# A change to a kernel

A Trainium2 kernel in raw Bass. Each change is traced through the code before it is run; then its result is given, and at the end why.

## The inputs

From the reference program:

~~~python
D_MODEL = 1024
BATCH = 1
SEQ = 512
DEPTH = 2
HEAD_DIM = 64
N_HEADS = D_MODEL // HEAD_DIM
BRANCH_WIDTH = N_HEADS * HEAD_DIM
N_MIXERS = 2
DILATED_PAIRS = ((128, 1), (512, 4), (2048, 16))
N_DIL_GROUPS = len(DILATED_PAIRS)
T5_BUCKETS = 32
T5_MAX_DISTANCE = 1024
GRID_W = 64
NA_ROWS = 8
NA_COLS = 16
NA_COL_BLOCK = 16
NA_SLAB = NA_COL_BLOCK + NA_COLS
RMS_EPS = 1e-6
NEG_INF = -1e30
N_A_LAYERS = (DEPTH + N_MIXERS - 1) // N_MIXERS
N_B_LAYERS = DEPTH // N_MIXERS
A_IN_COLS = N_DIL_GROUPS * 3 * BRANCH_WIDTH + BRANCH_WIDTH
B_IN_COLS = 4 * BRANCH_WIDTH
DEPTH_2 = 1
RWKV_HEADS = 8
RWKV_HEAD_DIM = 64
RWKV_WIDTH = RWKV_HEADS * RWKV_HEAD_DIM
DECAY_LORA = 64
ICLR_LORA = 64
GN_EPS = 64e-5
ATT_HEADS = 8
ATT_HEAD_DIM = 64
ATT_WIDTH = ATT_HEADS * ATT_HEAD_DIM
KV_LATENT = 128
IDX_HEADS = 8
IDX_HEAD_DIM = 64
TOPK_MAX = 256
Q_BLOCK = 128
NUM_BUCKETS = 32
MAX_DISTANCE = 128
NORM_EPS = 1e-6
N_SHIFT = 3 * RWKV_WIDTH + DECAY_LORA + ICLR_LORA
def setup_inputs(seed=0):
    out = dict(first_inputs(seed))
    for name, value in second_inputs(seed + 1).items():
        if name != "x":
            out[name + "_2"] = value
    return out
def setup_inputs(seed=0):
    import zlib
    import numpy as np
    out = dict(_drawn_inputs(seed))
    spreads = {}
    factors = {'norm_gain': 8.0,
     'a_q_gain': 8.0,
     'a_k_gain': 8.0,
     't5_bias': 8.0,
     'b_q_gain': 8.0,
     'b_k_gain': 8.0,
     'b_rpb': 7.016,
     'ada_b_2': 5.012,
     'norm_g_2': 4.584,
     'w2_2': 7.31,
     'a0_2': 2.811,
     'k_k_2': 49.984,
     'k_a_2': 4.95,
     'lnx_g_2': 64.0,
     'lnx_b_2': 200.0,
     'kv_norm_g_2': 24.944,
     'w_uk_2': 3.067,
     'rel_bias_2': 42.914,
     'w0_2': 3.783}
    for name, (base, spread) in spreads.items():
        noise = np.random.default_rng([zlib.crc32(name.encode()), seed]).standard_normal(out[name].shape)
        drawn = base * np.exp(spread * noise) if base else spread * noise
        out[name] = __import__('jax').numpy.asarray(drawn.astype(out[name].dtype))
    for name, factor in factors.items():
        out[name] = (out[name] * factor).astype(out[name].dtype)
    return out
~~~

## The kernel

This version passes the check below. Parts that the changes do not touch are left out, as marked.

~~~python
from contextlib import ExitStack
import numpy as np
import concourse.bass as bass
from concourse import mybir
F32 = mybir.dt.float32
F32R = mybir.dt.float32r
ALU = mybir.AluOpType
ACT = mybir.ActivationFunctionType
P = 128
SEQ = 512
D = 1024
KT = D // P
HEADS = 16
HD = 64
PAIRS = HEADS // 2
EPS = 1e-6
MODS = 3 * KT
ADA_SLOTS = 3
BH = 3
NEG = -1e30
HUGE = 3e38
LN_EXP_SET = "natural_log_exp_and_others"
T5_BUCKETS = 32
REL = 256
# ... lines 25 to 32 left out
CH = 64
NCH = SEQ // CH
LEVELS = 6
CONST_COLS = {}
def shape_constants():
# ... lines 38 to 43 left out
    segs = []
    for blk, k0, n in ((0, 0, 256), (1, 0, 384), (3, 256, 256)):
# ... lines 46 to 63 left out
    for group in (general, parts):
        at = 0
# ... lines 66 to 69 left out
    def buckets_a(rel):
        half, exact = T5_BUCKETS // 2, T5_BUCKETS // 4
# ... lines 72 to 106 left out
    T.held = []
    nc.all_engine_barrier()
def col(tile, k):
    return tile[:, k:k + 1]
def stage_in(nc, T, I):
    with ExitStack() as ctx:
        sb = lambda n, s: ctx.enter_context(nc.sbuf_tensor(n, s, F32))
        sem = lambda n: T.sem(n)
# ... lines 115 to 134 left out
        at = {8 * REL: REL}
        with nc.Block() as block:
# ... lines 137 to 186 left out
            def _(act):
# ... lines 188 to 192 left out
                for i in range(2):
                    half = slice(i * D // 2, (i + 1) * D // 2)
# ... lines 195 to 210 left out
                nc.scalar.activation(T.rn[:, :], ps_ss[:, :], ACT.Ln, scale=1.0 / D, bias=T.eps[:, 0:1]).then_inc(s_ln, 1)
                act.wait_ge(s_ln, 1)
                nc.scalar.activation(T.rn[:, :], T.rn[:, :], ACT.Exp, scale=-0.5).then_inc(s_ln, 1)
# ... lines 214 to 224 left out
def add_square(nc, dve, T, sq, squared, added, k):
# ... lines 226 to 228 left out
    nc.vector.tensor_tensor(T.rn[:, :], T.rn[:, :], sq[:, k % 2, :], ALU.add).then_inc(added, 1)
def split_product(nc, out, lh, ll, rh, rl, first, last):
    nc.tensor.matmul(out, lh, rl, start=first, stop=False)
    nc.tensor.matmul(out, ll, rh, start=False, stop=False)
    return nc.tensor.matmul(out, lh, rh, start=False, stop=last)
def attention_layer(nc, T, I, L):
    G = L.groups
    NQK = 2 * G
    GATE = NQK
    UNITS = NQK + 1 + (2 if L.turn_v else 4)
    NR = NQK + (2 if L.turn_v else 1)
    VB = 0 if L.turn_v else G
    RING = L.ring
# ... lines 242 to 248 stand in the diff
    w_out = I[L.w_out][0].rearrange("(k p) n -> p k n", p=P)
    X, Y, HH, HL = L.x, L.y, T.HH, T.HL
    N_RING = NR * PAIRS + KT
    order = [("ring", n) for n in range(RING)]
    feed = {}
    for p in range(PAIRS):
        for u in range(UNITS):
# ... lines 256 to 265 left out
    place = {b: n for n, b in enumerate(order)}
    def wait_slot_free(eng, b):
        if b[0] == "v":
            if b[1]:
                eng.wait_ge(s_proj, UNITS * b[1])
        elif b[1] >= RING:
            p, u = divmod(b[1] - RING, NR)
            if p < PAIRS:
                eng.wait_ge(s_proj, UNITS * p + u + 1)
            else:
                eng.wait_ge(s_op, b[1] - RING - NR * PAIRS + 1)
    def slot_of(b):
        return RING + b[2] if b[0] == "v" else b[1] % RING
    def block_src(b):
        if b[0] == "v":
            c0 = L.w_cols(NR + b[2], b[1])
            return w_in[:, :, c0:c0 + P]
        p, i = divmod(b[1], NR)
        if p < PAIRS:
            return w_in[:, :, L.w_cols(i, p):L.w_cols(i, p) + P]
        m = b[1] - NR * PAIRS
        return w_out[:, :, m * P:(m + 1) * P]
    with ExitStack() as ctx:
        sb = lambda n, s: ctx.enter_context(nc.sbuf_tensor(f"{name}_{n}", s, F32))
        pb = lambda n, s: ctx.enter_context(nc.psum_tensor(f"{name}_{n}", s, F32))
        rb = lambda n, s: ctx.enter_context(nc.sbuf_tensor(f"{name}_{n}", s, F32R))
        sem = lambda n: T.sem(f"{name}_{n}")
        raw = sb("w_raw", [P, RAW, KT, P])
        wh, wl = rb("w_high", [P, RING + VB, KT, P]), rb("w_low", [P, RING + VB, KT, P])
        qk = sb("qk", [P, 2, NQK, SEQ])
        vt = sb("v", [P, 2, 4, VW])
        gate = sb("gate", [P, 2, SEQ])
        sq = sb("sq", [P, 2, SEQ])
        sqh, sql = rb("sq_high", [P, SEQ]), rb("sq_low", [P, SEQ])
        gtmp = sq[:, 0, :]
        rn = sb("rn", [P, SEQ])
# ... lines 302 to 309 stand in the diff
        total = sb("total", [P, 2])
        inv = sb("inv", [P, 2])
        if L.turn_v:
            vfm = sb("v_feature_major", [P, SEQ])
        if L.masked:
            raw_bias = sb("raw_bias", [P, BH, L.raw_cols])
# ... lines 316 to 318 left out
            ada_w = sb("ada_w", [P, ADA_SLOTS, D])
            ada_sum = sb("ada_sum", [P, 3, D])
            s_as = sem("ada_summed")
            cvec, cact, adab = sb("cvec", [P, KT]), sb("cact", [P, KT]), sb("adab", [P, MODS])
            ps_mod = pb("mod", [P, 512])
# ... lines 324 to 332 stand in the diff
        s_wh, s_wl = sem("w_high"), sem("w_low")
        s_hh, s_yh = sem("h_high"), sem("y_high")
        s_yl = sem("y_low")
        s_bias = [sem(f"bias{i}") for i in range(BH)]
        s_bm = sem("bias_masked")
        s_nsq, s_nss, s_nln, s_nr, s_ht, s_h = sem("nsq"), sem("nss"), sem("nln"), sem("nr"), sem("ht"), sem("h")
        s_g, s_acc = sem("gains_ready"), sem("squares_added")
        s_proj, s_pf = sem("projected"), sem("proj_free")
# ... lines 341 to 351 stand in the diff
        @block.sync
        def _(sp):
            def load(n):
# ... lines 355 to 357 left out
            with nc.allow_non_contiguous_dma(reason="per-feature gains, once"):
                for half in range(2):
                    for n, (src, gi) in enumerate(L.gain_src):
                        sp.dma_start(gains[half * HD:(half + 1) * HD, n:n + 1], src(gi)).then_inc(s_small, 16)
            if L.masked:
                sp.dma_start(T.band[:, :], I["k_band"]).then_inc(s_band, 16)
                with nc.allow_non_contiguous_dma(reason="per-feature vectors, once"):
                    for dst, src, k in ((cvec, I["c_2"][0], KT), (adab, I["ada_b_2"][0], MODS)):
# ... lines 366 to 370 left out
        def _(pe):
            def sum_squares(p, u):
                n = NQK * p + u
# ... lines 374 to 378 left out
            def project(p, u):
                n = UNITS * p + u
                if n >= 2:
                    pe.wait_ge(s_pf, n - 1)
                out = ps_proj[:, n % 2, :]
                if u < NR:
                    b = ("ring", NR * p + u)
                    pe.wait_ge(s_wl, place[b] + 1)
                    i = slot_of(b)
                    for k in range(KT):
                        if n == 0:
                            pe.wait_ge(s_h, k + 1)
                        mm = split_product(nc, out, wh[:, i, k, :], wl[:, i, k, :], HH[:, k, :], HL[:, k, :], k == 0,
                                           k == KT - 1)
                        if k == 3 and 1 <= u <= NQK:
                            sum_squares(p, u - 1)
                elif L.turn_v:
                    pe.wait_ge(s_pf, UNITS * p + NQK + 2)
                    for c in range(4):
                        mm = nc.tensor.transpose(out[:, c * P:(c + 1) * P], vfm[:, c * P:(c + 1) * P], T.ident)
                else:
                    c = u - GATE - 1
                    if c == 0:
                        pe.wait_ge(s_wl, place["v", p, G - 1] + 1)
                    cs = slice(c * P, (c + 1) * P)
                    for k in range(KT):
                        mm = split_product(nc, out[:, 0:VW].rearrange("p (g n) -> p g n", g=G),
# ... lines 406 to 457 stand in the diff
                if k == 0:
                    pe.wait_ge(s_wl, place[b] + 1)
                    if m == 0:
                        pe.wait_ge(s_pf, UNITS * PAIRS)
# ... lines 462 to 469 left out
            def early_out(k):
                for m in range(EARLY):
                    out_product(m, k)
            def modulate(n):
                if n == 0:
                    pe.wait_ge(s_as, MODS)
                mm = nc.tensor.matmul(ps_mod[:, n:n + 1], ada_sum[:, n // KT, n % KT * P:(n % KT + 1) * P],
                                      T.ones[:, 0:1], start=True, stop=True)
                if n == MODS - 1:
# ... lines 479 to 502 stand in the diff
                if m >= EARLY:
                    for k in range(KT):
                        out_product(m, k)
            pe.wait_ge(s_ln, NQK * PAIRS)
# ... lines 507 to 509 left out
        def _(act):
            nc.scalar.preload_act_table_set(LN_EXP_SET)
            def load_bias(head):
                act.dma_start((raw_bias if L.masked else bias)[:, head % BH, :], L.bias_ap(head))\
                    .then_inc(s_bias[head % BH], 16)
# ... lines 515 to 520 left out
            for k in range(KT):
                act.wait_ge(s_ht, k + 1)
                nc.scalar.activation(HH[:, k, :], logits[:, k % 2, 0:SEQ], ACT.Copy).then_inc(s_hh, 1)
# ... lines 524 to 527 left out
            for head in range(BH):
                load_bias(head)
            def inv_norm(p, u):
                n = NQK * p + u
                act.wait_ge(s_ss, n + 1)
                if n:
                    act.wait_ge(s_pf, UNITS * p + u if u else UNITS * (p - 1) + NQK)
                nc.scalar.activation(rn[:, :], ps_ss[:, :], ACT.Ln, scale=1.0 / HD, bias=T.eps[:, 0:1]).then_inc(s_ln, 1)
                act.wait_ge(s_ln, n + 1)
                nc.scalar.activation(rn[:, :], rn[:, :], ACT.Exp, scale=-0.5).then_inc(s_r, 1)
            def after_projection(p, u):
                act.wait_ge(s_proj, UNITS * p + u + 1)
                if u < NQK:
                    n = NQK * p + u
                    if n >= 2:
                        act.wait_ge(s_sql, n - 1)
                    if p and u == 0:
                        act.wait_ge(s_pf, UNITS * (p - 1) + GATE + 1)
                    nc.scalar.activation(sq[:, u % 2, :], ps_proj[:, (UNITS * p + u) % 2, :], ACT.Square).then_inc(s_sq, 1)
                    act.wait_ge(s_sq, n + 1)
                    if n:
                        act.wait_ge(s_ss, n)
                    nc.scalar.activation(sqh[:, :], sq[:, u % 2, :], ACT.Copy).then_inc(s_sqh, 1)
                if u == GATE:
                    if p:
                        act.wait_ge(s_pf, UNITS * (p - 1) + GATE + 1)
                    act.wait_ge(s_sql, NQK * p + NQK - 1)
# ... lines 555 to 583 stand in the diff
            if L.masked:
                act.wait_ge(s_cin, 32)
                nc.scalar.activation(cact[:, :], cvec[:, :], ACT.Exp, scale=-1.0).then_inc(s_ce, 1)
            for u in range(UNITS):
                if 1 <= u <= NQK:
                    inv_norm(0, u - 1)
                after_projection(0, u)
# ... lines 591 to 611 stand in the diff
                    split_high(order[first_free + m])
                act.wait_ge(s_xn, m + 1)
                if m == 0:
                    act.wait_ge(s_pf, UNITS * PAIRS)
# ... lines 616 to 619 left out
            nc.scalar.activation(T.rn[:, :], ps_ss[:, :], ACT.Ln, scale=1.0 / D, bias=T.eps[:, 0:1]).then_inc(s_nln, 1)
            act.wait_ge(s_nln, 1)
            nc.scalar.activation(T.rn[:, :], T.rn[:, :], ACT.Exp, scale=-0.5).then_inc(s_nr, 1)
        @block.gpsimd
        def _(pool):
# ... lines 625 to 629 left out
            def mask(head):
                pool.wait_ge(s_bias[head % BH], 16 * (head // BH + 1))
                if head >= BH:
                    q, h = divmod(head - BH, 2)
                    pool.wait_ge(s_l2, SLOTS * q + SLOTS - 1 + h)
                for c0, w, r0, m0 in L.mask_plan:
                    nc.gpsimd.tensor_tensor(bias[:, head % BH, c0:c0 + w], raw_bias[:, head % BH, r0:r0 + w],
                                            T.band[:, m0:m0 + w], ALU.add).then_inc(s_bm, 1)
# ... lines 638 to 665 left out
        def _(dve):
            def h_low(k):
                dve.wait_ge(s_hh, k + 1)
                nc.vector.tensor_tensor(HL[:, k, :], logits[:, k % 2, 0:SEQ], HH[:, k, :], ALU.subtract).then_inc(s_h, 1)
# ... lines 670 to 677 left out
            dve.wait_ge(s_small, 16 * 2 * NQK)
            for n in range(0, NQK, 2):
                nc.vector.tensor_scalar(col(gains, n), col(gains, n), HD ** -0.5, None, ALU.mult).then_inc(s_g, 1)
            dve.wait_ge(s_g, G)
            def take(p, u):
                n = UNITS * p + u
                src = ps_proj[:, n % 2, :]
                d = p % 2
                if u < NQK:
                    dve.wait_ge(s_r, NQK * p + u + 1)
                    if u % 2 == 0:
                        out = qk[:, d, u, :].rearrange("p (r j) -> p r j", j=P)[:, :, ::-1]
                        v = lambda x: x.rearrange("p (r j) -> p r j", j=P)
                        nc.vector.scalar_tensor_tensor(out=out, in0=v(src), scalar=col(gains, u), in1=v(rn[:, :]),
                                                       op0=ALU.mult, op1=ALU.mult).then_inc(s_pf, 1)
                    else:
                        nc.vector.scalar_tensor_tensor(out=qk[:, d, u, :], in0=src, scalar=col(gains, u), in1=rn[:, :],
                                                       op0=ALU.mult, op1=ALU.mult).then_inc(s_pf, 1)
                elif u == GATE:
                    dve.wait_ge(s_ge, p + 1)
                    nc.vector.tensor_scalar(gtmp, gtmp, 1.0, None, ALU.add).then_inc(s_gs, 1)
                    dve.wait_ge(s_gs, 2 * p + 1)
                    nc.vector.reciprocal(gtmp, gtmp).then_inc(s_gs, 1)
                    dve.wait_ge(s_gs, 2 * p + 2)
                    nc.vector.tensor_tensor(gate[:, d, :], src, gtmp, ALU.mult).then_inc(s_pf, 1)
                elif L.turn_v:
                    dve.wait_ge(s_proj, n + 1)
                    out = vfm[:, :] if u == GATE + 1 else vt[:, d, :, :].rearrange("p c n -> p (c n)")
                    nc.vector.tensor_copy(out, src).then_inc(s_pf, 1)
# ... lines 707 to 714 stand in the diff
                else:
                    dve.wait_ge(s_bias[head % BH], 16 * (head // BH + 1))
                dve.wait_ge(s_S, A + 1)
# ... lines 718 to 759 stand in the diff
                nc.vector.tensor_scalar(cact[:, :], cact[:, :], 1.0, None, ALU.add).then_inc(s_c, 1)
                dve.wait_ge(s_c, 1)
                nc.vector.reciprocal(cact[:, :], cact[:, :]).then_inc(s_c, 1)
                dve.wait_ge(s_c, 2)
# ... lines 764 to 789 stand in the diff
                        dve.wait_ge(s_c, 3)
                        nc.vector.tensor_scalar(into, rows, col(cact, 0), None, ALU.mult).then_inc(s_as, 1)
                    else:
                        dve.wait_ge(s_as, n - 2)
                        nc.vector.scalar_tensor_tensor(out=into, in0=rows, scalar=col(cact, n // 3), in1=into,
                                                       op0=ALU.mult, op1=ALU.add).then_inc(s_as, 1)
            if L.masked:
                dve.wait_ge(s_mod, 1)
                nc.vector.tensor_tensor(T.mod[:, :], ps_mod[:, 0:MODS], adab[:, :], ALU.add)
            for m in range(KT):
                dve.wait_ge(s_op, m + 1)
                out, i0, i1 = L.reorder(L.x_out[:, m, :], ps_proj[:, m % 2, :], X[:, m, :])
                nc.vector.tensor_tensor(out, i0, i1, ALU.add).then_inc(s_xn, 1)
# ... lines 803 to 805 left out
def layer_a(T, I):
    L = Space()
    L.name, L.index, L.groups = "a", 0, 3
# ... lines 809 to 815 stand in the diff
    L.gain_src = [((lambda g: I["a_q_gain"][0, g].rearrange("(d o) -> d o", o=1)) if t == 0 else
                   (lambda g: I["a_k_gain"][0, g].rearrange("(d o) -> d o", o=1)), g)
                  for g in range(3) for t in range(2)]
# ... lines 819 to 826 stand in the diff
    def reorder(out, psum, x):
        o = out.rearrange("p (j c r) -> p c r j", j=16, c=4, r=8)
        v = lambda a: a.rearrange("p (c r j) -> p c r j", c=4, r=8, j=16)
        return o, v(psum), v(x)
    L.reorder = reorder
    return L
def layer_b(T, I):
    L = Space()
    L.name, L.index, L.groups = "b", 1, 1
# ... lines 836 to 853 stand in the diff
                                  ap=[[8, 16], [B_Y * 8, 8], [1, 384]])
    def reorder(out, psum, x):
# ... lines 856 to 858 left out
    L.reorder = reorder
    return L
class Ring:
    def __init__(self, nc, T, name, tile, blocks):
# ... lines 863 to 865 left out
        for n, pieces in enumerate(blocks):
# ... lines 867 to 873 left out
    def at(self, n):
# ... lines 875 to 877 left out
C_COLS = dict(pr=0, pk=512, pv=1024, wdad=1536, za=1664, q=2176, ckv=2688, zb=2816, qi=3328, ki=3840, wi=3904,
# ... lines 879 to 883 left out
def modulated_projections(nc, T, I):
    X, HH, HL = T.X0, T.HH, T.HL
    with ExitStack() as ctx:
        sb = lambda n, s: ctx.enter_context(nc.sbuf_tensor(f"m_{n}", s, F32))
        pb = lambda n, s: ctx.enter_context(nc.psum_tensor(f"m_{n}", s, F32))
        sem = lambda n: T.sem(f"m_{n}")
# ... lines 890 to 913 left out
        for kind in ("ckv", "ki", "qi"):
            n = 4 if kind == "qi" else 1
            for j in range(n):
                plan.append((kind, TILE0[kind] + j))
                c0 = C_COLS[kind] + j * P
# ... lines 919 to 1040 left out
def sparse_attention(nc, T, I):
# ... lines 1042 to 1045 left out
    with ExitStack() as ctx:
        sb = lambda n, s: ctx.enter_context(nc.sbuf_tensor(f"s_{n}", s, F32))
        pb = lambda n, s: ctx.enter_context(nc.psum_tensor(f"s_{n}", s, F32))
        sem = lambda n: T.sem(f"s_{n}")
        wuk, wuv = sb("wuk", [P, 512]), sb("wuv", [P, 512])
        rb = lambda n, s: ctx.enter_context(nc.sbuf_tensor(f"s_{n}", s, F32R))
        kt, vt = sb("kt", [P, 4, SEQ]), sb("vt", [P, 4, 512])
# ... lines 1053 to 1058 left out
        now, before = sb("now", [P, 2, SEQ]), T.Y[:, 2:4, :]
# ... lines 1060 to 1062 left out
        logits, probs, pt = sb("logits", [P, 2, SEQ]), sb("probs", [P, 2, SEQ]), sb("pt", [P, 4, P])
        relu = probs
        peak, total, inv = sb("peak", [P, 2]), sb("total", [P, 2]), sb("inv", [P, 2])
        ytok = T.rn[:, 0:2 * P].rearrange("p (n t) -> p n t", t=P)
        ps_p = pb("proj", [P, 2, 512])
        ps_s = pb("scores", [P, 2, 512])
        ps_a = ps_s
        ps_pt = pb("turned", [P, 512])
        ps_o, ps_y = pb("o", [P, 512]), pb("y", [P, 512])
# ... lines 1072 to 1076 left out
        s_S, s_l, s_exp, s_T, s_pt, s_O, s_rc, s_o, s_YT, s_y = (
            sem(n) for n in ("scores", "logits", "probs", "turned", "pt", "o", "inv", "o_kept", "y_turned", "y_kept"))
# ... lines 1079 to 1095 left out
        def _(sp):
            def load(u):
                c0 = plan[u][2]
# ... lines 1099 to 1112 left out
        def _(pe):
# ... lines 1114 to 1139 left out
            for n, (i, h) in enumerate(index):
                w = (i + 1) * P
                hp = slice(h % 2 * HD, (h % 2 + 1) * HD)
# ... lines 1143 to 1150 left out
            for g in range(NUN + 4):
                if g < NUN:
                    i, h = units[g]
                    hp = slice(h % 2 * HD, (h % 2 + 1) * HD)
# ... lines 1155 to 1187 left out
        def _(act):
# ... lines 1189 to 1198 left out
            def take(u):
                kind, tile, _ = plan[u]
                src = ps_p[:, u % 2, :]
                act.wait_ge(s_proj, u + 1)
                if kind == "q":
                    v = lambda a: a.rearrange("p (r j) -> p r j", j=P)
                    nc.scalar.activation(v(T.tile(tile))[:, :, ::-1], v(src), ACT.Copy, scale=HD ** -0.5).then_inc(s_pt_k, 1)
                else:
                    n = u - 4
                    if n == 0:
                        act.wait_ge(s_onemu, 1)
                        act.wait_ge(s_zero, 1)
                    if n >= 2:
                        act.wait_ge(s_mix, n - 1)
                    nc.scalar.activation(now[:, n % 2, :], src, ACT.Copy, scale=col(one_mu, tile))
                    nc.scalar.activation(before[:, n % 2, 1:SEQ], src[:, 0:SEQ - 1], ACT.Copy,
                                         scale=col(mu, tile)).then_inc(s_pt_k, 1)
                if u + SPLIT < NU:
                    split_high(u + SPLIT)
# ... lines 1218 to 1227 left out
            for g in range(NUN + 1):
                if g < NUN:
# ... lines 1230 to 1234 left out
                    nc.scalar.activation(probs[:, g % 2, 0:w], logits[:, g % 2, 0:w], ACT.Exp, scale=-1.0,
                                         bias=col(peak, g % 2), accum_out=col(total, g % 2)).then_inc(s_exp, 1)
# ... lines 1237 to 1280 left out
        def _(dve):
# ... lines 1282 to 1335 left out
            at = 0
# ... lines 1337 to 1356 left out
def recurrent(nc, T, I):
# ... lines 1358 to 1361 left out
    STEPS = [("mt", "v"), ("nt", "v"), ("pq", "v"), ("at", "s"), ("bt", "s"), ("kt", "s"), ("vt", "s"), ("m0", "v")]
# ... lines 1363 to 1369 left out
    BANKS = 4
    with ExitStack() as ctx:
        sb = lambda n, s: ctx.enter_context(nc.sbuf_tensor(f"r_{n}", s, F32))
        pb = lambda n, s: ctx.enter_context(nc.psum_tensor(f"r_{n}", s, F32))
        sem = lambda n: T.sem(f"r_{n}")
        bd = {n: sb("bd_" + n, [P, NCH, P]) for n in ("a", "b", "k", "bh", "kh", "v")}
        mt, nt, X, XT, Z, vt = (sb(n, [P, NCH, P]) for n in ("mt", "nt", "x", "xt", "z", "vt"))
        qt = sb("qt", [P, NCH, CH])
        xat, gg, bt, kc = (sb(n, [P, 2, NCH, P]) for n in ("xat", "gg", "bt", "kc"))
        ptm = sb("pt", [P, 2, NCH, CH])
# ... lines 1380 to 1389 left out
        T.before, T.upto, T.pairs = part("before"), part("upto"), part("pairs")
        T.levels = part("levels").rearrange("p (n t) -> p n t", t=P)
# ... lines 1392 to 1437 left out
        def _(pe):
# ... lines 1439 to 1458 left out
            def matrices(p, i, half):
                name = STEPS[i][0]
                n = step_no(p, name, half)
                bank = ps_m[n % BANKS]
# ... lines 1463 to 1580 left out
        def _(pool):
# ... lines 1582 to 1602 left out
            def prepare(p):
                g = nc.gpsimd
                carry = lambda c: hkeep(p - 2, c) if p >= 2 else None
                ch = lambda x: x[:, :].rearrange("p (c n) -> p c n", n=CH)
# ... lines 1607 to 1662 left out
        def _(act):
# ... lines 1664 to 1699 left out
            def take(p, i, half):
                name, e = STEPS[i]
                if e != "s":
                    return
                n = step_no(p, name, half)
                bank = ps_m[n % BANKS]
                d, cs = p % 2, slice(4 * half, 4 * half + 4)
                act.wait_ge(s_m, n + 1)
                dst = {"at": xat, "bt": bt, "kt": kc, "nv": gg, "kv": kc, "gg": gg, "xa": xat}.get(name)
                if name == "at" and half == 0 and p >= 2:
                    act.wait_ge(s_ym, NCH * (p - 1))
                if name == "vt":
                    out, src = vt[:, cs, :], bank[:, :, :]
                elif name == "qv":
                    out, src = T.Y[:, p, 4 * half * CH:4 * (half + 1) * CH].rearrange("p (c n) -> p c n", n=CH), bank[:, :, 0:CH]
                else:
                    out, src = dst[:, d, cs, :], bank[:, :, :]
                nc.scalar.activation(out, src, ACT.Copy).then_inc(s_take["s"], 1)
# ... lines 1718 to 1728 left out
            for p in range(NP):
                act.wait_ge(s_gn, NP + p + 1)
                nc.scalar.activation(t[p][:, :], ps_m[p].rearrange("p a b -> p (a b)"), ACT.Ln, scale=1.0 / HD,
                                     bias=geps[:, 0:1]).then_inc(s_gs, 1)
# ... lines 1733 to 1735 left out
        def _(dve):
# ... lines 1737 to 1760 left out
            def take(p, i, half):
# ... lines 1762 to 1765 left out
                bank = ps_m[n % BANKS]
# ... lines 1767 to 1841 left out
def merge(nc, T, I, out):
    X, HH, HL, Y = T.X0, T.HH, T.HL, T.Y
    BANKS = 6
    SPLIT = 3
    with ExitStack() as ctx:
        sb = lambda n, s: ctx.enter_context(nc.sbuf_tensor(f"f_{n}", s, F32))
        pb = lambda n, s: ctx.enter_context(nc.psum_tensor(f"f_{n}", s, F32))
        sem = lambda n: T.sem(f"f_{n}")
# ... lines 1850 to 1864 left out
        s_proj, s_exp, s_step, s_take = sem("projected"), sem("exp"), sem("step"), sem("taken")
        s_y, s_m = sem("gated"), sem("merged")
# ... lines 1867 to 1869 left out
        s_sq, s_ss, s_ln, s_r, s_o, s_turn, s_tok = (
# ... lines 1871 to 1880 left out
        for j in range(8):
            c0 = (C_COLS["za"] + j * P) if j < 4 else (C_COLS["zb"] + (j - 4) * P)
# ... lines 1883 to 1909 left out
        def _(pe):
# ... lines 1911 to 1925 left out
            for n in range(8):
                r, half = n // 2, n % 2
# ... lines 1928 to 2052 left out
def build(nc, I, out):
# ... lines 2054 to 2056 left out
    with ExitStack() as ctx:
        sb = lambda n, s: ctx.enter_context(nc.sbuf_tensor(n, s, F32))
        T = Space()
        T.held = []
        def sem(name):
            T.held.append(nc.alloc_semaphore(name=name))
            return T.held[-1]
        T.sem = sem
        T.stored = nc.alloc_semaphore(name="stored")
        T.consts = sb("consts", [P, CONST_COLS["all"][1]])
        part = lambda n: T.consts[:, CONST_COLS[n][0]:CONST_COLS[n][0] + CONST_COLS[n][1]]
        T.ident, T.ones, T.pair_ones = part("ident"), part("ones"), part("pair_ones")
        T.X0, T.Y = sb("X0", [P, KT, SEQ]), sb("Y", [P, KT, SEQ])
        T.HH, T.HL = (ctx.enter_context(nc.sbuf_tensor(n, [P, KT, SEQ], F32R)) for n in ("h_high", "h_low"))
        T.pair_ones_r = ctx.enter_context(nc.sbuf_tensor("pair_ones_r", [P, P], F32R))[:, :]
        T.eps = sb("eps", [P, 1])
        T.norm_gain = sb("norm_gain", [P, 3, KT])
        T.rn = sb("rn", [P, SEQ])
        T.mod, T.wi = sb("mod", [P, MODS]), sb("wi", [P, 32])
        T.causal = part("causal")
# ... lines 2077 to 2099 left out
    arrays, I = {}, {}
# ... lines 2101 to 2103 left out
        I[name] = nc.dram_tensor(f"in_{name}_dram", a.shape, _mybir.dt.from_np(a.dtype), kind="ExternalInput").ap()
# ... lines 2105 to 2108 left out
~~~

## The check

Each version is built for the chip and then run in the instruction-level simulator with its race detector on. The run must end, and the outputs must be finite and agree with the reference within bounds. A version can fail by a data race, a semaphore race, a deadlock, NaN or inf, wrong values, a read of memory that it has not written, or a refusal by the build. The simulator fills memory that was never written with NaN and refuses most reads of bytes that still belong to an earlier tile.

## Change 1, to the kernel above

~~~diff
--- before.py
+++ after.py
@@ -242,7 +242,8 @@
     RAW = L.raw
     SLOTS = 8
     EARLY = 2
-    N_ATT = PAIRS * SLOTS
+    ROWS = 4
+    STEPS = PAIRS * ROWS
     VW = G * P
     name = L.name
     w_in = I[L.w_in][0].rearrange("(k p) n -> p k n", p=P)
@@ -302,8 +303,7 @@
         bias = sb("bias", [P, BH, L.bias_cols])
         logits = sb("logits", [P, 2, max(L.max_cols, SEQ)])
         probs = sb("probs", [P, 2, L.max_cols])
-        pt = sb("pt", [P, L.max_cols // P, P])
-        ytok = sb("ytok", [P, 2, P])
+        pt = sb("pt", [P, 2, L.max_cols // P, P])
         gains = sb("gains", [P, NQK])
         ngain = T.norm_gain[:, L.index, :]
         peak = sb("peak", [P, 4])
@@ -324,9 +324,8 @@
             s_cin, s_ce, s_c, s_mod = sem("c_in"), sem("c_exp"), sem("c_step"), sem("mod")
             s_ada = [sem(f"ada{i}") for i in range(ADA_SLOTS)]
         ps_proj = pb("proj", [P, 2, 512])
-        ps_s = pb("scores", [P, L.score_cols])
+        ps_s = pb("scores", [P, L.score_banks, 512])
         ps_pt = pb("turned", [P, 2, 512])
-        ps_o = pb("o", [P, 512])
         ps_ss = pb("ss", [P, 512])
         s_small = sem("gains_in")
         s_w = [sem(f"w{i}") for i in range(RAW)]
@@ -341,11 +340,12 @@
         s_sq, s_ss, s_ln, s_r = sem("squared"), sem("sum_sq"), sem("ln"), sem("r")
         s_sqh, s_sql = sem("sq_high"), sem("sq_low")
         s_ge, s_gs = sem("gate_exp"), sem("gate_step")
+        s_Sh = sem("shared_bank_half")
         s_S, s_l1, s_l2 = sem("scores_ready"), sem("peak_a"), sem("logits_ready")
         s_exp = sem("probs_ready")
         s_Ta, s_Tb, s_pa, s_pbk = sem("turned_a"), sem("turned_b"), sem("pt_a"), sem("pt_b")
-        s_O, s_rc, s_o = sem("o_ready"), sem("inv_ready"), sem("o_kept")
-        s_YT, s_y = sem("y_turned"), sem("y_kept")
+        s_O, s_rc, s_pn = sem("o_ready"), sem("inv_ready"), sem("probs_normal")
+        s_y = sem("y_kept")
         s_op, s_xn = sem("out_proj"), sem("x_new")
         in_slot = [[u for u in range(UNITS) if L.at[u] == s] for s in range(SLOTS)]
         block = ctx.enter_context(nc.Block())
@@ -406,52 +406,57 @@
                                            HH[:, k, cs], HL[:, k, cs], wh[:, RING:, k, :], wl[:, RING:, k, :], k == 0,
                                            k == KT - 1)
                 mm.then_inc(s_proj, 1)
-            def scores(p, a):
-                A, r, h, d = SLOTS * p + a, a // 2, a % 2, p % 2
-                if a == 0:
+            def scores(t):
+                p, r = divmod(t, ROWS)
+                if r == 0:
                     pe.wait_ge(s_pf, UNITS * p + NQK)
-                if A:
-                    pe.wait_ge(s_l2, A)
-                hp = slice(h * HD, (h + 1) * HD)
-                for c0, kt, k0, w in L.score_plan[r]:
-                    mm = nc.tensor.matmul(ps_s[:, c0:c0 + w], qk[hp, d, 2 * kt, r * P:(r + 1) * P],
-                                          qk[hp, d, 2 * kt + 1, k0:k0 + w], start=True, stop=True)
-                mm.then_inc(s_S, 1)
-            def turn(p, a):
-                A, r = SLOTS * p + a, a // 2
-                pe.wait_ge(s_exp, A + 1)
+                if t:
+                    pe.wait_ge(s_l2, 2 * t)
+                shared = [n for n, piece in enumerate(L.score_plan[r]) if piece[1] == 2]
+                for n, (h, bank, c0, kt, k0, w, final) in enumerate(L.score_plan[r]):
+                    hp = slice(h * HD, (h + 1) * HD)
+                    if shared and n == shared[2]:
+                        pe.wait_ge(s_Sh, t + 1)
+                    mm = nc.tensor.matmul(ps_s[:, bank, c0:c0 + w], qk[hp, p % 2, 2 * kt, r * P:(r + 1) * P],
+                                          qk[hp, p % 2, 2 * kt + 1, k0:k0 + w], start=True, stop=True)
+                    if final:
+                        mm.then_inc(s_S, 1)
+                    if shared and n == shared[1]:
+                        mm.then_inc(s_Sh, 1)
+            def turn(t, h):
+                A, r = 2 * t + h, t % ROWS
+                pe.wait_ge(s_pn, A + 1)
                 n = len(L.chunks[r])
-                if A:
+                if t:
+                    pe.wait_ge(s_y, t)
+                if L.bank_per_head:
+                    if t:
+                        pe.wait_ge(s_pbk if h else s_pa, t)
+                elif A:
                     pe.wait_ge(s_pa, A)
                     pe.wait_ge(s_pbk, A)
-                split = (n + 1) // 2
-                for c in range(split):
-                    mm = nc.tensor.transpose(ps_pt[:, 0, c * P:(c + 1) * P], probs[:, A % 2, c * P:(c + 1) * P], T.ident)
-                mm.then_inc(s_Ta, 1)
-                for c in range(split, n):
-                    mm = nc.tensor.transpose(ps_pt[:, 1, (c - split) * P:(c - split + 1) * P],
-                                             probs[:, A % 2, c * P:(c + 1) * P], T.ident)
-                mm.then_inc(s_Tb, 1)
-            def apply_v(p, a):
-                A, r, h, d = SLOTS * p + a, a // 2, a % 2, p % 2
-                if a == 0:
+                for c in range(n):
+                    bank, c0 = L.turn_at(h, c)
+                    mm = nc.tensor.transpose(ps_pt[:, bank, c0:c0 + P], probs[:, h, c * P:(c + 1) * P], T.ident)
+                    if c == L.act_chunks(h, n) - 1:
+                        mm.then_inc(s_Ta, 1)
+                    elif c == n - 1:
+                        mm.then_inc(s_Tb, 1)
+            def apply_v(t):
+                p, r = divmod(t, ROWS)
+                if r == 0:
                     pe.wait_ge(s_pf, UNITS * (p + 1))
-                pe.wait_ge(s_pa, A + 1)
-                pe.wait_ge(s_pbk, A + 1)
-                if A:
-                    pe.wait_ge(s_o, A)
-                if A >= 3:
-                    pe.wait_ge(s_y, (A - 1) // 2)
+                kept = t + 1 if L.bank_per_head else 2 * t + 2
+                pe.wait_ge(s_pa, kept)
+                pe.wait_ge(s_pbk, kept)
+                bank, c0 = L.o_at(t)
                 ch = L.chunks[r]
                 for c, (vtile, vg) in enumerate(ch):
-                    mm = nc.tensor.matmul(ps_o[:, 0:HD], pt[:, c, :],
-                                          vt[:, d, vtile, vg * P + h * HD:vg * P + (h + 1) * HD],
-                                          start=(c == 0), stop=(c == len(ch) - 1))
+                    for h in range(2):
+                        mm = nc.tensor.matmul(ps_pt[h * HD:(h + 1) * HD, bank, c0:c0 + P],
+                                              vt[:, p % 2, vtile, vg * P + h * HD:vg * P + (h + 1) * HD], pt[:, h, c, :],
+                                              start=(c == 0), stop=(c == len(ch) - 1))
                 mm.then_inc(s_O, 1)
-            def turn_y(p, r):
-                n = 4 * p + r
-                pe.wait_ge(s_o, min(2 * n + 3, N_ATT))
-                nc.tensor.transpose(ps_o[:, P:2 * P], ytok[:, r % 2, :], T.ident).then_inc(s_YT, 1)
             def out_product(m, k):
                 b = ("ring", NR * PAIRS + m)
                 i = slot_of(b)
@@ -479,24 +484,25 @@
                     mm.then_inc(s_mod, 1)
             for u in range(UNITS):
                 project(0, u)
-            for g in range(N_ATT + 4):
-                if g < N_ATT:
-                    scores(g // SLOTS, g % SLOTS)
-                if 1 <= g <= N_ATT:
-                    turn((g - 1) // SLOTS, (g - 1) % SLOTS)
-                if 2 <= g <= N_ATT + 1:
-                    apply_v((g - 2) // SLOTS, (g - 2) % SLOTS)
-                if g < N_ATT - SLOTS:
-                    for u in in_slot[g % SLOTS]:
-                        project(g // SLOTS + 1, u)
-                elif g < N_ATT:
-                    if L.masked:
-                        for n in range(3 * (g % SLOTS), 3 * (g % SLOTS) + 3):
-                            modulate(n)
-                    if g % SLOTS >= 2:
-                        early_out(g % SLOTS - 2)
-                if g >= 4 and g % 2 == 0 and (g - 4) // 2 < 4 * PAIRS:
-                    turn_y((g - 4) // 8, (g - 4) // 2 % 4)
+            for t in range(STEPS + 1):
+                p, r = divmod(t, ROWS)
+                if t < STEPS:
+                    scores(t)
+                for half in range(2):
+                    slot = 2 * r + half
+                    if t:
+                        turn(t - 1, half)
+                    if p < PAIRS - 1:
+                        for u in in_slot[slot]:
+                            project(p + 1, u)
+                    elif t < STEPS:
+                        if L.masked:
+                            for n in range(3 * slot, 3 * slot + 3):
+                                modulate(n)
+                        if slot >= 2:
+                            early_out(slot - 2)
+                if t:
+                    apply_v(t - 1)
             for k in range(KT - 2, KT):
                 early_out(k)
             for m in range(KT):
@@ -555,29 +561,33 @@
                     nc.scalar.activation(gtmp, ps_proj[:, (UNITS * p + u) % 2, :], ACT.Exp, scale=-1.0).then_inc(s_ge, 1)
                 for b in feed[p, u]:
                     split_high(b)
-            def exps(p, a):
-                A = SLOTS * p + a
-                n = sum(w for _, _, _, w in L.score_plan[a // 2])
+            def exps(t, h):
+                A, p, r = 2 * t + h, t // ROWS, t % ROWS
+                n = P * len(L.chunks[r])
                 act.wait_ge(s_l2, A + 1)
-                if A >= 2:
+                if t and L.bank_per_head:
+                    act.wait_ge(s_Tb if h else s_Ta, t)
+                elif t:
                     act.wait_ge(s_Tb, A - 1)
-                    act.wait_ge(s_rc, A - 1)
-                nc.scalar.activation(probs[:, A % 2, 0:n], logits[:, A % 2, 0:n], ACT.Exp, scale=-1.0,
-                                     bias=col(peak, 2 * (A % 2) + 1), accum_out=col(total, A % 2)).then_inc(s_exp, 1)
-                if a >= SLOTS - 2 and 2 * p + a % 2 + BH < HEADS:
-                    load_bias(2 * p + a % 2 + BH)
+                nc.scalar.activation(probs[:, h, 0:n], logits[:, h, 0:n], ACT.Exp, scale=-1.0,
+                                     bias=col(peak, 2 * h + 1), accum_out=col(total, h)).then_inc(s_exp, 1)
+                if r == ROWS - 1 and 2 * p + h + BH < HEADS:
+                    load_bias(2 * p + h + BH)
             def y_high(k):
                 act.wait_ge(s_y, 4 * (k + 1))
                 if k == 0:
                     act.wait_ge(s_proj, UNITS * PAIRS)
                 nc.scalar.activation(HH[:, k, :], Y[:, k, :], ACT.Copy).then_inc(s_yh, 1)
-            def keep_pt(p, a):
-                A = SLOTS * p + a
-                split = (len(L.chunks[a // 2]) + 1) // 2
-                act.wait_ge(s_Ta, A + 1)
-                if A:
-                    act.wait_ge(s_O, A)
-                nc.scalar.activation(pt[:, 0:split, :], ps_pt[:, 0, 0:split * P].rearrange("p (c n) -> p c n", n=P),
+            def keep_pt(t, h):
+                A = 2 * t + h
+                n = L.act_chunks(h, len(L.chunks[t % ROWS]))
+                if n == 0:
+                    return
+                bank, c0 = L.turn_at(h, 0)
+                act.wait_ge(s_Ta, t + 1 if L.bank_per_head else A + 1)
+                if t:
+                    act.wait_ge(s_O, t)
+                nc.scalar.activation(pt[:, h, 0:n, :], ps_pt[:, bank, c0:c0 + n * P].rearrange("p (c n) -> p c n", n=P),
                                      ACT.Copy).then_inc(s_pa, 1)
             def load_ada(n):
                 act.dma_start(ada_w[:, n % ADA_SLOTS, :], ada[:, n // 3, n % 3, :]).then_inc(s_ada[n % ADA_SLOTS], 16)
@@ -591,21 +601,24 @@
             if L.masked:
                 for n in range(ADA_SLOTS):
                     load_ada(n)
-            for g in range(N_ATT + 4):
-                if g < N_ATT:
-                    exps(g // SLOTS, g % SLOTS)
-                if 1 <= g <= N_ATT:
-                    keep_pt((g - 1) // SLOTS, (g - 1) % SLOTS)
-                if g < N_ATT - SLOTS:
-                    for u in in_slot[g % SLOTS]:
-                        if 1 <= u <= NQK:
-                            inv_norm(g // SLOTS + 1, u - 1)
-                        after_projection(g // SLOTS + 1, u)
-                if N_ATT - SLOTS <= g < N_ATT - 1:
-                    y_high(g - N_ATT + SLOTS)
-                if L.masked and g % 2 == 0 and g and ADA_SLOTS + g // 2 - 1 < MODS:
-                    act.wait_ge(s_as, g // 2)
-                    load_ada(ADA_SLOTS + g // 2 - 1)
+            for t in range(STEPS + 1):
+                p, r = divmod(t, ROWS)
+                for half in range(2):
+                    slot = 2 * r + half
+                    if t:
+                        keep_pt(t - 1, half)
+                    if t < STEPS:
+                        exps(t, half)
+                    if p < PAIRS - 1:
+                        for u in in_slot[slot]:
+                            if 1 <= u <= NQK:
+                                inv_norm(p + 1, u - 1)
+                            after_projection(p + 1, u)
+                    elif t < STEPS and slot < KT - 1:
+                        y_high(slot)
+                if L.masked and t and ADA_SLOTS + t - 1 < MODS:
+                    act.wait_ge(s_as, t)
+                    load_ada(ADA_SLOTS + t - 1)
             y_high(KT - 1)
             for m in range(KT):
                 if first_free + m < len(order):
@@ -707,8 +720,8 @@
                 else:
                     dve.wait_ge(s_proj, n + 1)
                     nc.vector.tensor_copy(vt[:, d, u - GATE - 1, :], src[:, 0:VW]).then_inc(s_pf, 1)
-            def soft_peak(p, a):
-                A, r, h, d = SLOTS * p + a, a // 2, a % 2, p % 2
+            def soft_peak(t, h):
+                A, p, r = 2 * t + h, t // ROWS, t % ROWS
                 head = 2 * p + h
                 if L.masked:
                     dve.wait_ge(s_bm, 3 * (head + 1))
@@ -718,42 +731,39 @@
                 if A >= 2:
                     dve.wait_ge(s_exp, A - 1)
                 segs = L.bias_plan[r]
-                last = col(peak, 2 * (A % 2) + 1)
-                for n, (c0, w, b0) in enumerate(segs):
+                first, last = col(peak, 2 * h), col(peak, 2 * h + 1)
+                for n, (banks, c0, w, l0, b0) in enumerate(segs):
                     final = n == len(segs) - 1
                     if n:
                         dve.wait_ge(s_l1, A + 1)
                     nc.vector.tensor_tensor_reduce(
-                        logits[:, A % 2, c0:c0 + w], ps_s[:, c0:c0 + w], bias[:, head % BH, b0:b0 + w], -1.0,
-                        HUGE if n == 0 else col(peak, 2 * (A % 2)), ALU.add, ALU.min,
-                        last if final else col(peak, 2 * (A % 2))).then_inc(s_l2 if final else s_l1, 1)
-            def invert(p, a):
-                A = SLOTS * p + a
+                        logits[:, h, l0:l0 + w], ps_s[:, banks[h], c0[h]:c0[h] + w], bias[:, head % BH, b0:b0 + w], -1.0,
+                        HUGE if n == 0 else first, ALU.add, ALU.min,
+                        last if final else first).then_inc(s_l2 if final else s_l1, 1)
+            def normal(t, h):
+                A = 2 * t + h
+                n = P * len(L.chunks[t % ROWS])
                 dve.wait_ge(s_exp, A + 1)
-                if A >= 2:
-                    dve.wait_ge(s_o, A - 1)
-                nc.vector.reciprocal(col(inv, A % 2), col(total, A % 2)).then_inc(s_rc, 1)
-            def keep_pt(p, a):
-                A = SLOTS * p + a
-                n = len(L.chunks[a // 2])
-                split = (n + 1) // 2
-                dve.wait_ge(s_Tb, A + 1)
-                if A:
-                    dve.wait_ge(s_O, A)
-                nc.vector.tensor_copy(pt[:, split:n, :], ps_pt[:, 1, 0:(n - split) * P].rearrange("p (c n) -> p c n", n=P))\
-                    .then_inc(s_pbk, 1)
-            def keep_o(p, a):
-                A, r, h = SLOTS * p + a, a // 2, a % 2
-                dve.wait_ge(s_O, A + 1)
+                nc.vector.reciprocal(col(inv, h), col(total, h)).then_inc(s_rc, 1)
                 dve.wait_ge(s_rc, A + 1)
-                if A >= 4:
-                    dve.wait_ge(s_YT, (A - 2) // 2)
-                nc.vector.tensor_scalar(ytok[:, r % 2, h * HD:(h + 1) * HD], ps_o[:, 0:HD], col(inv, A % 2), None,
-                                        ALU.mult).then_inc(s_o, 1)
-            def keep_y(p, r):
-                n = 4 * p + r
-                dve.wait_ge(s_YT, n + 1)
-                nc.vector.tensor_tensor(Y[:, p, r * P:(r + 1) * P][:, ::-1], ps_o[:, P:2 * P],
+                nc.vector.tensor_scalar(probs[:, h, 0:n], probs[:, h, 0:n], col(inv, h), None, ALU.mult).then_inc(s_pn, 1)
+            def keep_pt(t, h):
+                A = 2 * t + h
+                n = len(L.chunks[t % ROWS])
+                n0 = L.act_chunks(h, n)
+                if n0 == n:
+                    return
+                bank, c0 = L.turn_at(h, n0)
+                dve.wait_ge(s_Tb, t + 1 if L.bank_per_head else A + 1)
+                if t:
+                    dve.wait_ge(s_O, t)
+                nc.vector.tensor_copy(pt[:, h, n0:n, :],
+                                      ps_pt[:, bank, c0:c0 + (n - n0) * P].rearrange("p (c n) -> p c n", n=P)).then_inc(s_pbk, 1)
+            def keep_y(t):
+                p, r = divmod(t, ROWS)
+                bank, c0 = L.o_at(t)
+                dve.wait_ge(s_O, t + 1)
+                nc.vector.tensor_tensor(Y[:, p, r * P:(r + 1) * P][:, ::-1], ps_pt[:, bank, c0:c0 + P],
                                         gate[:, p % 2, r * P:(r + 1) * P][:, ::-1], ALU.mult).then_inc(s_y, 1)
             if L.masked:
                 dve.wait_ge(s_ce, 1)
@@ -764,26 +774,28 @@
                 nc.vector.tensor_tensor(cact[:, :], cact[:, :], cvec[:, :], ALU.mult).then_inc(s_c, 1)
             for u in range(UNITS):
                 take(0, u)
-            for g in range(N_ATT + 4):
-                if g < N_ATT:
-                    soft_peak(g // SLOTS, g % SLOTS)
-                if 1 <= g <= N_ATT:
-                    invert((g - 1) // SLOTS, (g - 1) % SLOTS)
-                    keep_pt((g - 1) // SLOTS, (g - 1) % SLOTS)
-                if 2 <= g <= N_ATT + 1:
-                    keep_o((g - 2) // SLOTS, (g - 2) % SLOTS)
-                if g < N_ATT - SLOTS:
-                    for u in in_slot[g % SLOTS]:
-                        if u and not (L.turn_v and u == UNITS - 1):
-                            take(g // SLOTS + 1, u - 1)
-                        if L.turn_v and u == UNITS - 2:
-                            take(g // SLOTS + 1, u)
-                    if g % SLOTS == SLOTS - 1:
-                        take(g // SLOTS + 1, UNITS - 1)
-                if g >= 4 and g % 2 == 0 and (g - 4) // 2 < 4 * PAIRS:
-                    keep_y((g - 4) // 8, (g - 4) // 2 % 4)
-                if L.masked and g % 2 == 1 and g // 2 < MODS:
-                    n = g // 2
+            for t in range(STEPS + 1):
+                p, r = divmod(t, ROWS)
+                if t < STEPS:
+                    soft_peak(t, 0)
+                    soft_peak(t, 1)
+                for half in range(2):
+                    if t:
+                        keep_pt(t - 1, half)
+                    if p < PAIRS - 1:
+                        for u in in_slot[2 * r + half]:
+                            if u and not (L.turn_v and u == UNITS - 1):
+                                take(p + 1, u - 1)
+                            if L.turn_v and u == UNITS - 2:
+                                take(p + 1, u)
+                    if t < STEPS:
+                        normal(t, half)
+                if p < PAIRS - 1 and r == ROWS - 1:
+                    take(p + 1, UNITS - 1)
+                if t:
+                    keep_y(t - 1)
+                if L.masked and t < MODS:
+                    n = t
                     dve.wait_ge(s_ada[n % ADA_SLOTS], 16 * (n // ADA_SLOTS + 1))
                     rows, into = ada_w[:, n % ADA_SLOTS, :], ada_sum[:, n % 3, :]
                     if n < 3:
@@ -809,7 +821,7 @@
     L.w_in, L.w_out = "a_w_in", "a_w_out"
     L.x, L.y, L.x_out = T.X0, T.Y, T.Y
     L.ring, L.raw, L.v_after, L.turn_v = 3, 2, [1, 3, 5], False
-    L.score_cols = 1024
+    L.score_banks, L.bank_per_head = 3, False
     width = HEADS * HD
     L.w_cols = lambda i, p: ((i // 2 * 3 + i % 2) * width if i < 6 else 9 * width if i == 6
                              else ((i - 7) * 3 + 2) * width) + p * P
@@ -819,8 +831,13 @@
     L.at = [0, 0, 1, 2, 3, 3, 4, 5, 6, 6, 7]
     L.masked = False
     L.bias_cols, L.max_cols = A_BIAS, 768
-    L.score_plan = [[(0, 0, 0, 512), (512, 1, r * P, P), (640, 2, r * P, P)] for r in range(4)]
-    L.bias_plan = [[(0, 512, (3 - r) * P), (512, 256, 7 * P)] for r in range(4)]
+    L.score_plan = [[(0, 0, 0, 0, 0, 256, False), (1, 2, 256, 1, r * P, P, False), (1, 2, 384, 2, r * P, P, False),
+                     (0, 0, 256, 0, 256, 256, False), (1, 1, 0, 0, 0, 256, False), (0, 2, 0, 1, r * P, P, False),
+                     (0, 2, P, 2, r * P, P, True), (1, 1, 256, 0, 256, 256, True)] for r in range(4)]
+    L.bias_plan = [[((0, 1), (0, 0), 512, 0, (3 - r) * P), ((2, 2), (0, 256), 256, 512, 7 * P)] for r in range(4)]
+    L.act_chunks = lambda h, n: 4
+    L.turn_at = lambda h, c: (c // 4, c % 4 * P)
+    L.o_at = lambda t: (1, 256 + t % 2 * P)
     L.chunks = [[(c, 0) for c in range(4)] + [(r, 1), (r, 2)] for r in range(4)]
     L.bias_ap = lambda h: bass.AP(tensor=I["scr_a"].tensor, offset=h * A_ROWS * REL,
                                   ap=[[1, P], [REL, A_ROWS], [1, P]])
@@ -836,18 +853,22 @@
     L.w_in, L.w_out = "b_w_in", "b_w_out"
     L.x, L.y, L.x_out = T.Y, T.X0, T.X0
     L.ring, L.raw, L.v_after, L.turn_v = 3, 3, [], True
-    L.score_cols = 512
+    L.score_banks, L.bank_per_head = 2, True
     width = HEADS * HD
     L.w_cols = lambda i, p: (0, 1, 3, 2)[i] * width + p * P
     L.gain_src = [(lambda g: I["b_q_gain"][0].rearrange("(d o) -> d o", o=1), 0),
                   (lambda g: I["b_k_gain"][0].rearrange("(d o) -> d o", o=1), 0)]
-    L.at = [0, 1, 2, 4, 6]
+    L.at = [0, 2, 4, 6, 7]
     L.masked = True
     L.bias_cols, L.raw_cols, L.max_cols = B_MASK, 384, 384
     spans = [(0, 256), (0, 384), (P, 384), (256, 256)]
     seg0 = [0, 256, 256, 640]
-    L.score_plan = [[(0, 0, k0, w)] for k0, w in spans]
-    L.bias_plan = [[(0, w, s0)] for (k0, w), s0 in zip(spans, seg0)]
+    L.score_plan = [[(h, h, n * P, 0, k0 + n * P, P, n == w // P - 1) for n in range(w // P) for h in range(2)]
+                    for k0, w in spans]
+    L.bias_plan = [[((0, 1), (0, 0), w, 0, s0)] for (k0, w), s0 in zip(spans, seg0)]
+    L.act_chunks = lambda h, n: 0 if h else n
+    L.turn_at = lambda h, c: (h, c * P)
+    L.o_at = lambda t: (t % 2, 384)
     L.chunks = [[(k0 // P + c, 0) for c in range(w // P)] for k0, w in spans]
     L.mask_plan = [(0, 256, P, 0), (256, 384, 0, 256), (640, 256, 0, 640)]
     L.bias_ap = lambda h: bass.AP(tensor=I["scr_b"].tensor, offset=h * 8 * B_Y * 8,
~~~

### Trace

1. The hunks, in order.
- Constants: `ROWS = 4`, `STEPS = 32` replace `N_ATT`.
- `pt` gains a head axis; `ytok` and `ps_o` go; `ps_s` becomes `[P, score_banks, 512]`.
- Semaphores: `s_Sh`, `s_pn` are new; `s_o`, `s_YT` go.
- TensorE: `scores(t)` covers both heads; `turn` waits `s_pn`; `apply_v` writes `ps_pt` by partition half; `turn_y` goes; new loop.
- ScalarE: `exps`, `keep_pt`, loop; `exps` loses its `s_rc` wait.
- VectorE: `soft_peak` by bank, `normal` scales `probs` in place, `keep_y` reads `ps_pt`; loop.
- Plans for layers a and b; layer b `L.at = [0, 2, 4, 6, 7]`.

2. Space and shapes. Layer a PSUM: proj 2, scores 3, turned 2, ss 1, so 8 banks. Layer b: 2+2+2+1+mod 1 = 8. `pt` in layer a grows 3072 bytes, `ytok` frees 1024; the SBUF total cannot be formed. `apply_v` takes a `[128, 64]` stationary operand and writes 64 partitions from 0 or 64, 128 fp32 columns. `normal` reads SBUF with a `[P, 1]` scalar.

3. Row tiles in `scores`, layer a. Head 0 operands start at partition 0, head 1 at 64: different row tiles. The Trainium skill, page "PSUM — Partial Sum Buffer", says writes from different row tiles into one bank need synchronisation. Bank 2 pieces are n = 1, 2 (h=1) and 5, 6 (h=0), so `shared = [1, 2, 5, 6]`. Piece 2 increments `s_Sh`; piece 5 waits `s_Sh >= t + 1`. The next step's piece 1 follows `pe.wait_ge(s_l2, 2 * t)`. Bank 0 has only h=0, bank 1 only h=1. In layer b bank equals head and `shared` is empty.

4. Does a score write meet a VectorE read in one bank? Layer a: piece 6 gives `s_S = 2t+1`, after which `soft_peak(t, 0)` reads bank 0 and bank 2 columns 0:256; only piece 7, in bank 1, is still running. Piece 7 gives `2t+2`. Layer b: head 0's final piece precedes head 1's final piece, which writes bank 1 while VectorE reads bank 0. The bias segments map bank 2 columns 0:256 to h=0 and 256:512 to h=1, as written. The chained `first` scalar waits `s_l1 >= A + 1`, one increment per head.

5. `turn` and the two `keep_pt`, layer a (n = 6, `act_chunks` 4). Chunks 0..3 fill bank 0, chunk 3 increments `s_Ta`; chunks 4, 5 fill bank 1 columns 0:256, chunk 5 increments `s_Tb`. ScalarE reads bank 0, VectorE bank 1. `turn(0, 1)` (A=1) waits `s_pa >= 1`, `s_pbk >= 1`; `turn(31, 1)` waits 63 of each. Layer b: h=0 goes to bank 0 with `s_Ta` at c = n-1; for h=1 `act_chunks - 1 = -1` never matches, so `s_Tb` fires at c = n-1. One increment each per step, matching waits of `t + 1`.

6. `apply_v` and `keep_y`. Layer a waits `s_pa`, `s_pbk >= 2t+2`, then writes bank 1 columns 256:384 or 384:512. Layer b waits `t + 1` and writes column 384:512 of bank `t % 2`, past the at most 384 turned columns. The two open groups share a bank but lie in quadrants 0-1 and 2-3; the same PSUM page says such groups are independent. `keep_y` waits `s_O >= t + 1`; the next `turn` waits `s_y >= t` before writing either bank. `pt` is rewritten behind `s_O >= t`. The output is features by reversed queries, the layout the removed `turn_y` produced, and normalising before the transpose gives the same product.

7. `probs`, `total`, `inv` without `s_rc`, `s_o`. Layer a: `exps` (A ≥ 2) waits `s_Tb >= A - 1`, which is `turn` A-2, same head; that turn waited `s_pn >= A - 1`, which followed both reads in `normal`. Layer b: `s_Ta` or `s_Tb >= t` does the same. The reciprocal rewrites `inv` after `s_exp >= A + 1`, which lies behind that chain. `logits` and `peak` keep `s_exp >= A - 1`.

8. Double buffers of the projections. `take(p+1, ·)` writes `qk[d]`, last read by `scores(4p-1)`; it follows `soft_peak(4p, ·)` on VectorE, whose `s_S` wait covers a later matmul, and matmuls end in order (the Trainium skill, "TensorE: Matmul & The Clock Gate"). `gate[d]` was last read by `keep_y(4p-1)` at the end of t=4p. Layer a: gate is u=6, taken when u=7 is at slot 5 (t=4p+2), behind `s_ge`, hence `s_proj`, hence `turn(4p, ·)` with `s_y >= 4p`. Layer b: gate is taken at slot 6. `vt` writes come at slots 6-7, after `apply_v(4p-1)` on TensorE.

9. Cycle search, layer a, `in_slot` = {0:[0,1], 1:[2], 2:[3], 3:[4,5], 4:[6], 5:[7], 6:[8,9], 7:[10]}. At slot 0, `project(1)` needs `inv`-free inputs only; `take(0)` needs `inv_norm(0)`, which ScalarE issues after `exps(t, 0)`. `project(2)` at slot 1 waits `s_pf` for `take(0)`; VectorE reaches it after `keep_pt(t-1, 0)`, issued by `turn(t-1, 0)` earlier. `turn(t-1, 1)` needs `normal(t-1, 1)` from the previous trip. Slot 3: `project(5)` waits `take(3)`, triggered by u=4 in the same slot and needing `sum_squares(3)` inside `project(4)`. `apply_v(4p+4)` waits `s_pf >= 11(p+2)`, given by `take(p+1, 10)` at r=3.

10. Layer b, UNITS 5, NR 4. Slot 6, u=3: `take(2)` then `take(3)`. Slot 7, u=4: the transposes wait `s_pf >= 5p + 4`, which `take(3)` gives; VectorE skips u=4 in the slot and takes it at r=3. `take(3)` needs `project(3)`, issued after `turn(t-1, 0)`. No wait points forward.

11. Tail, t = 28..31. `y_high(0)` waits `s_y >= 4` and `s_proj >= UNITS * 8`, both met by t=27. `y_high(6)` needs 28, given at t=28; `y_high(7)` needs 32, given at t=32. `early_out(k)` at slot k+2 follows `y_high(k)` at slot k; its waits on the low half and the `feed` order (lines 256-265, 462-469, 638-665) are left out. Ada sums run at t = 0..23; `load_ada(t+2)` waits `s_as >= t`, freeing the slot of sum t-1; sum n waits for a load issued at t = n-2. `modulate` starts at t=28 with `s_as = 24`.

12. Bias ring. Layer a: `load_bias(head+3)` follows `exps`, which waited `s_l2 >= A + 1` at r=3, the last read of that slot. Layer b `mask(3)` waits `s_l2 >= 7`, which is `soft_peak(3, 0)`, head 0's last read, and its load is issued at t=3; `soft_peak(4, 1)` needs it and nothing at t=3 depends on t=4.

13. Weighing. No step reached a fault. The riskiest new access is bank 2 of `ps_s`, written from two row tiles, closed by `pe.wait_ge(s_Sh, t + 1)`; next is the output in `ps_pt`, closed by `pe.wait_ge(s_y, t)`. The remaining doubt is the unformed SBUF total and the left-out tail waits. The forecast is a pass.

Verdict before the run: it passes the check (chance of passing: 66 in 100).

### Result

The version passed the check. It also gave the right result on a Trainium2 chip.

## Why change 1 passed

A near version failed with a data race:

~~~text
PsumBankConflict: PSUM bank conflict (core 0): PE WRITE(a_turned) and the earlier DVE READ(a_turned) both use PSUM bank 6, partitions 0-31, and nothing orders them: the earlier instruction is DVE instruction #80 and engine PE is only synchronized with DVE instructions through #76.
Prior Instruction I-6228 : DVE TensorTensor wait:S[a_o_ready]>=1 out=[dt.float32@Y_set+127:[[4096, 128], [-1, 128]]] in=[dt.float32@a_turned_set+768:[[1024, 128], [1, 128]], dt.float32@a_gate_set+127:[[1024, 128], [-1, 128]]] op=AluOpType.mult  update:S[a_y_kept]++1
[cut]
~~~

From that version to this one (the hunks that bear on the fault; 7 others are left out):

~~~diff
--- before.py
+++ after.py
@@ -428,21 +428,26 @@
                 pe.wait_ge(s_pn, A + 1)
                 n = len(L.chunks[r])
-                if A >= L.turn_lag:
-                    pe.wait_ge(s_pa, A - L.turn_lag + 1)
-                    pe.wait_ge(s_pbk, A - L.turn_lag + 1)
+                if t:
+                    pe.wait_ge(s_y, t)
+                if L.bank_per_head:
+                    if t:
+                        pe.wait_ge(s_pbk if h else s_pa, t)
+                elif A:
+                    pe.wait_ge(s_pa, A)
+                    pe.wait_ge(s_pbk, A)
                 for c in range(n):
                     bank, c0 = L.turn_at(h, c)
                     mm = nc.tensor.transpose(ps_pt[:, bank, c0:c0 + P], probs[:, h, c * P:(c + 1) * P], T.ident)
-                    if c == L.act_chunks(n) - 1:
+                    if c == L.act_chunks(h, n) - 1:
                         mm.then_inc(s_Ta, 1)
-                mm.then_inc(s_Tb, 1)
+                    elif c == n - 1:
+                        mm.then_inc(s_Tb, 1)
             def apply_v(t):
                 p, r = divmod(t, ROWS)
                 if r == 0:
                     pe.wait_ge(s_pf, UNITS * (p + 1))
-                pe.wait_ge(s_pa, 2 * t + 2)
-                pe.wait_ge(s_pbk, 2 * t + 2)
-                if t >= 2:
-                    pe.wait_ge(s_y, t - 1)
+                kept = t + 1 if L.bank_per_head else 2 * t + 2
+                pe.wait_ge(s_pa, kept)
+                pe.wait_ge(s_pbk, kept)
                 bank, c0 = L.o_at(t)
                 ch = L.chunks[r]
~~~

The tightest place is bank 1 of `ps_pt` in layer a. It now holds both turned chunks 4 and 5 (columns 0:256) and the `apply_v` output (256:384 or 384:512).

The Trainium skill, page "PSUM — Partial Sum Buffer", gives the rule. Two engines in one bank and quadrant at once collide even at disjoint columns. The message applies the same rule.

Its earlier instruction I-6228 is `keep_y(0)`: it waits `a_o_ready >= 1` and reads `a_turned_set+768`, which is 512 + 256, bank 1 column 256. The TensorE write is cut from the message. It is likely chunk 4 of `turn(1, 0)`.

In the near version that turn waited only for `s_pn`, `s_pa` and `s_pbk`. In layer a those counts reach `normal(1, 0)` and at most the `keep_pt(0, 1)` copies (`L.turn_lag` is not printed); VectorE issues `normal(1, 0)` and its own copy before `keep_y(0)`, and the `s_pa` copy is ScalarE's. The only printed `s_y` wait on TensorE was `pe.wait_ge(s_y, t - 1)` in `apply_v`, for t ≥ 2, which protects the same output columns but not the bank.

This version puts `pe.wait_ge(s_y, t)` at the head of `turn`, so `keep_y(t - 1)` completes before either bank is written. `apply_v(t)` follows `turn(t, ·)` on TensorE, so the wait removed from it is covered. In the original kernel the `Y` read came from the separate `ps_o` bank.

The trace in hindsight. Step 6 decided it: "the next `turn` waits `s_y >= t` before writing either bank". It did not spell out that the read and the write touch different columns and clash only by bank. Step 13 ranked this access second, behind `s_Sh`; the near run shows it breaks without that line. Removing `s_Sh` is not run.

Step 11 rested on left-out lines for `early_out` and the `feed` order, and step 2 left the SBUF total unformed. The build and the completed run settle both doubts.

To carry over. When a change drops a PSUM tensor and moves its output into spare columns of a bank that TensorE also fills for another purpose, check that every TensorE write to that bank waits for the other engine's last read of it. A wait that protects only the same columns is not enough.
